# A change to a kernel

A Trainium2 kernel in raw Bass. Each change is traced through the code before it is run; then its result is given, and at the end why.

## The inputs

From the reference program:

~~~python
D_MODEL = 1024
BATCH = 1
SEQ = 512
DEPTH = 1
N_HEADS = 8
QK_NOPE_DIM = 64
QK_ROPE_DIM = 32
V_HEAD_DIM = 64
Q_LORA_RANK = 256
KV_LORA_RANK = 128
ATTN_WIDTH = N_HEADS * V_HEAD_DIM
CONV_WIDTH = 512
CONV_K = 3
N_BRANCH = 2
BRANCH_WIDTH = 512
D_FF = 2816
N_SUB = 3
ROPE_THETA = 10000.0
Q_BLOCK = 128
EPS = 1e-6
IN_COLS = Q_LORA_RANK + KV_LORA_RANK + QK_ROPE_DIM + 3 * CONV_WIDTH + N_BRANCH * D_MODEL
GRID_W = 64
CTX_LEN = 256
D_FOURIER = 256
FOURIER_GROUPS = 4
D_CONV = 256
CONV_WIDTH_2 = 31
N_NA_HEADS = 8
NA_HEAD_DIM = 64
D_NA = N_NA_HEADS * NA_HEAD_DIM
WIN_ROWS = 8
WIN_COLS = 16
QKV_START = D_FOURIER + 2 * D_CONV
KV_START = QKV_START + D_NA
D_IN = QKV_START + 3 * D_NA
D_MIX = D_FOURIER + D_CONV + D_NA
D_FF_2 = 4 * D_MODEL
N_MOD = 6
RMS_EPS = 1e-6
LN_EPS = 1e-5
_drawn_inputs = setup_inputs
def setup_inputs(seed=0):
    out = dict(first_inputs(seed))
    for name, value in second_inputs(seed + 1).items():
        if name != "x":
            out[name + "_2"] = value
    return out
def setup_inputs(seed=0):
    import zlib
    import numpy as np
    out = dict(_drawn_inputs(seed))
    spreads = {}
    factors = {'b_ada': 2.979,
     'q_a_norm': 8.0,
     'kv_a_norm': 8.0,
     'q_norm_nope': 8.0,
     'k_norm_nope': 8.0,
     'q_norm_rope': 8.0,
     'k_norm_rope': 8.0,
     'norm1_g_2': 4.511,
     'conv_dw_b_2': 30.781,
     'conv_norm_g_2': 20.909,
     'conv_norm_b_2': 49.707,
     'conv_pw_b_2': 44.007,
     'na_rpb_2': 8.0,
     'norm2_g_2': 3.664}
    for name, (base, spread) in spreads.items():
        noise = np.random.default_rng([zlib.crc32(name.encode()), seed]).standard_normal(out[name].shape)
        drawn = base * np.exp(spread * noise) if base else spread * noise
        out[name] = __import__('jax').numpy.asarray(drawn.astype(out[name].dtype))
    for name, factor in factors.items():
        out[name] = (out[name] * factor).astype(out[name].dtype)
    return out
~~~

## The kernel

This version passes the check below. Parts that the changes do not touch are left out, as marked.

~~~python
import numpy as np
import concourse.bass as bass
from concourse import mybir
from contextlib import ExitStack, contextmanager
F32 = mybir.dt.float32
F32R = mybir.dt.float32r
I32 = mybir.dt.int32
ALU = mybir.AluOpType
ACT = mybir.ActivationFunctionType
AX = mybir.AxisListType
P = 128
D = 1024
KC = D // P
S = 512
TT = S // P
CTX = 256
FF = 2816
EPS, LN_EPS = 1e-6, 1e-5
H = 8
DN, DR, DV = 64, 32, 64
DQ = DN + DR
QR, KR = 256, 128
CW, CK = 512, 3
COLS, ROWS = 64, 8
WIN = 16
QC = 16
KW = 32
NEAR = (0, QC // 2, QC // 2 + WIN, 2 * WIN)
VARIANT = (0, 1, 1, 2)
RPB_R, RPB_C = 2 * ROWS - 1, 2 * WIN - 1
SPAN = (ROWS - 1) * RPB_C + KW + WIN
BIAS_BANKS = (2, 3, 5)
SPAN_IN = SPAN - SPAN % 16
CW2, CK2 = 256, 31
PAD2 = CK2 // 2
DH = 64
NEG = -1e30
ROUND = 1.5 * 2.0 ** 23
HALF_TURN = float(np.float32(np.pi)) - 2.0 ** -22
TURN = (6.28125, 0.0019354820251464844, -1.7484555314695172e-07)
RING = 4
LEAD = 3
STRIP = KC * P
GEM = 256
GEM_RING = 4
FOLD = GEM // 32
FFN_PARTS = [(0, 8), (8, 8), (16, 6)]
FFN_STRIPS = sum(2 * n + KC for _, n in FFN_PARTS)
U_FFN0 = 0
U_LATENT = U_FFN0 + FFN_STRIPS
U_CONV = U_LATENT + 4
U_GATE = U_CONV + 12
U_BRANCH = U_GATE + 16
U_OUT = U_BRANCH + KC
U_FFN1 = U_OUT + KC
U_CTX = U_FFN1 + FFN_STRIPS
U_IN2 = U_CTX + 8
U_OUT2 = U_IN2 + 18
U_MLP = U_OUT2 + KC
MLP_PARTS = 4
STRIPS = U_MLP + MLP_PARTS * 2 * KC
V_NORM, V_N1G, V_N2G, V_FIN = 0, 24, 32, 40
V_QA, V_KVA, V_DWB, V_LNG, V_LNB, V_PWB, V_CONV, V_ROWS = 48, 50, 51, 53, 55, 57, 59, 71
# ... lines 64 to 66 left out
class Tally:
    def __init__(self, sem):
        self.sem, self.n, self.it, self.per, self.start = sem, 0, None, 0, 0
    def enter(self, it, per):
        self.it, self.per, self.start = it, per, self.n
    def leave(self, times):
        assert self.n == self.start + self.per, (self.sem, self.n, self.start, self.per)
        self.n, self.it = self.start + self.per * times, None
    def add(self, k=1):
        self.n += k
        return self.n if self.it is None else self.it * self.per + self.n
@contextmanager
def loop(eng, times, *tallies):
    if times == 1:
        yield 0
        return
    with eng.Fori(0, times) as it:
        for t, per in tallies:
            t.enter(it, per)
        yield it
        for t, per in tallies:
            t.leave(times)
def block_pair_kernel(nc, a, out):
    with ExitStack() as ctx:
        place = [(nc.sbuf_base + 63) // 64 * 64]
        def sb(name, shape, dt=F32, over=None):
            size = int(np.prod(shape[1:])) * 4
            offset = place[0] if over is None else over
            if over is None:
                place[0] += (size + 63) // 64 * 64
            t = nc.alloc_sbuf_tensor_at(name, shape, dt, offset=offset)
            where[name] = offset
            return t
        where = {}
        X = sb("X", [P, KC * S])
        H_HI = sb("H_HI", [P, KC * S], F32R)
        H_LO = sb("H_LO", [P, KC * S], F32R)
        place[0] += 64
        A_HI = sb("A_HI", [P, KC * S], F32R)
        A_LO = sb("A_LO", [P, KC * S], F32R)
        RAW = sb("RAW", [P, RING * STRIP])
        W_HI = sb("W_HI", [P, RING * STRIP], F32R)
        W_LO = sb("W_LO", [P, RING * STRIP], F32R)
        COL1 = sb("COL1", [P, V_ROWS + 1])
        CRAW = sb("CRAW", [P, 3 * KC])
        COL2 = sb("COL2", [P, M_CTX])
        COL3 = sb("COL3", [P, 2 * CK2])
        CSIL = sb("CSIL", [P, 3 * KC])
        IDENT = sb("IDENT", [P, P])
        ONES = sb("ONES", [P, P])
        FLIP = sb("FLIP", [P, P])
        SUM32 = sb("SUM32", [P, 32])
        MOD = sb("MOD", [P, M_COLS])
        AMOD = sb("AMOD", [P, A_COLS])
        GHALF = sb("GHALF", [P, 3 * KC])
        CONST = sb("CONST", [P, 4])
        STAT = sb("STAT", [P, 256])
        FOLDED = sb("FOLDED", [P, M_COLS * 4])
        SQ = sb("SQ", [P, 2 * S])
        UN = sb("UN", [P, 2 * S])
        NRM = sb("NRM", [P, 4 * S], over=where["SQ"])
        RINV = sb("RINV", [P, S])
        DIAG = sb("DIAG", [P, S], over=where["RINV"])
        RMS = sb("RMS", [P, 2 * TT])
        SG = sb("SG", [P, 2 * S], over=where["SQ"])
        HF = sb("HF", [P, 2 * S], over=where["UN"])
        SSUM = sb("SSUM", [P, S])
        scratch = place[0]
        assert scratch + 60 * 1024 <= nc.sbuf_usable_end, (scratch, nc.sbuf_usable_end)
        GBUF = sb("GBUF", [P, GEM_RING * KC * GEM], over=scratch)
        GACC = sb("GACC", [P, 2 * GEM], over=scratch + GEM_RING * KC * GEM * 4)
        PBUF = sb("PBUF", [P, 3 * KC * GEM], over=scratch + 35 * 1024)
        GTURN = sb("GTURN", [P, GEM], over=where["GACC"] + 2 * GEM * 4)
        GATES = sb("GATES", [P, 2 * KC * S], over=scratch)
        XV = sb("XV", [P, 4 * S], over=scratch)
        UPAD = S + CK - 1
        UB = sb("UB", [P, 4 * UPAD], over=scratch + 4 * S * 4)
        QTOK = sb("QTOK", [P, TT * H * DQ], over=scratch + 2 * KC * S * 4)
        KTOK = sb("KTOK", [P, TT * H * DQ], over=where["QTOK"] + TT * H * DQ * 4)
        KRF = sb("KRF", [DR, S], over=where["QTOK"])
        V = sb("V", [P, TT * H * DV], over=where["QTOK"])
        small = [where["KTOK"] + TT * H * DQ * 4]
        def small_sb(name, shape, dt=F32):
            t = sb(name, shape, dt, over=small[0])
            small[0] += (int(np.prod(shape[1:])) * 4 + 31) // 32 * 32
            assert small[0] <= nc.sbuf_usable_end
            return t
        POS = small_sb("POS", [P, TT], I32)
        FREQ = small_sb("FREQ", [P, DR // 2])
        HEADW = small_sb("HEADW", [P, 2 * DN + 2 * DR])
        KRT = small_sb("KRT", [P, TT * DR])
        CAUSAL = small_sb("CAUSAL", [P, P])
        ANGLE = small_sb("ANGLE", [P, 3 * TT * DR // 2])
        COS = small_sb("COS", [P, TT * DR // 2])
        SIN = small_sb("SIN", [P, TT * DR // 2])
        UQ = sb("UQ", [P, 2 * H * DQ], over=where["A_HI"])
        CKVT = sb("CKVT", [P, S], over=where["A_HI"] + 2 * H * DQ * 4)
        UKV = sb("UKV", [P, H * (DN + DV)], over=where["A_LO"])
        CQT = sb("CQT", [P, 2 * S], over=where["A_LO"] + H * (DN + DV) * 4)
        QT = sb("QT", [DQ, H * S], over=where["H_HI"])
        KT = sb("KT", [DQ, H * S], over=where["H_LO"])
        PROB = sb("PROB", [P, 4 * S], over=where["V"] + TT * H * DV * 4)
        PT = sb("PT", [P, 3 * S], over=where["PROB"] + 4 * S * 4)
        assert where["PT"] + 3 * S * 4 <= where["KTOK"] + TT * H * DQ * 4
        TQ0 = sb("TQ0", [P, H * DQ], over=where["SQ"])
        TQ1 = sb("TQ1", [P, H * DQ], over=where["UN"])
        CTOK = sb("CTOK", [P, 2 * D], over=scratch + 51 * 1024)
        C_HI = sb("C_HI", [P, KC * CTX], F32R, over=scratch + 35 * 1024)
        C_LO = sb("C_LO", [P, KC * CTX], F32R, over=scratch + 43 * 1024)
        KEYS = S + CTX
        KT2 = sb("KT2", [P, 4 * KEYS], over=scratch)
        QZ = sb("QZ", [P, 8 * S], over=scratch + 12 * 1024)
        VT = sb("VT", [P, 2 * TT * ROWS * KW], over=scratch + 28 * 1024)
        VW = sb("VW", [P, 8 * H * DH], over=scratch + 36 * 1024)
        VTC = sb("VTC", [P, 4 * CTX], over=scratch + 52 * 1024)
        VC = sb("VC", [P, 2 * H * DH], over=scratch + 56 * 1024)
        MASK = sb("MASK", [P, 3 * KW], over=scratch + 60 * 1024)
        assert scratch + 60 * 1024 + 3 * KW * 4 <= nc.sbuf_usable_end
        TCOS = sb("TCOS", [P, TT * S], over=where["A_HI"])
        TSIN = sb("TSIN", [P, TT * S], over=where["A_LO"])
        UT = sb("UT", [P, 2 * S], over=where["A_HI"] + 4 * S * 4)
        FT = sb("FT", [P, 2 * S], over=where["A_HI"] + 4 * S * 4)
        ACC = sb("ACC", [P, 2 * S], over=where["A_HI"] + 6 * S * 4)
        CPAD = S + CK2 - 1
        CV = sb("CV", [P, 2 * CPAD], over=where["A_LO"] + 4 * S * 4)
        DFEAT = sb("DFEAT", [P, 2 * P], over=where["CV"] + 2 * CPAD * 4 // 64 * 64 + 64)
        WF = sb("WF", [P, 2 * 2 * P], over=where["DFEAT"] + 2 * P * 4)
        assert where["WF"] + 4 * P * 4 <= where["A_LO"] + KC * S * 4
        PW = sb("PW", [P, 2 * CW2], over=where["RINV"])
        BIAS = sb("BIAS", [P, 3 * H * ROWS * KW], over=where["H_HI"])
        RPB = sb("RPB", [P, H * SPAN_IN + 16], over=where["H_LO"] + 4 * S * 4)
        assert where["RPB"] + H * SPAN_IN * 4 + 64 == where["A_HI"]
        CSQ = sb("CSQ", [P, 2 * S], over=where["CV"])
        UC = sb("UC", [P, TT * S], over=where["SQ"])
        PT2 = sb("PT2", [P, 3 * S], over=where["RPB"])
        PROB2 = sb("PROB2", [P, 4 * S], over=where["SQ"])
        XTOK = sb("XTOK", [P, TT * D], over=where["A_HI"])
        ROWS1 = sb("ROWS1", [V_ROWS, P], over=where["A_LO"])
        ROWS2 = sb("ROWS2", [M_CTX, P], over=where["A_LO"] + 512)
        ROWS3 = sb("ROWS3", [2 * CK2, P], over=where["A_LO"] + 1024)
        GROW = sb("GROW", [1, 3 * GEM], over=where["A_LO"] + 2048)
        YT = sb("YT", [P, KC * S], over=where["H_HI"])
        YTOK = sb("YTOK", [P, TT * D], over=where["A_HI"])
        bank = [ctx.enter_context(nc.psum_tensor(f"bank{i}", [P, S], F32)) for i in range(8)]
        def sem(name):
            return ctx.enter_context(nc.semaphore(name))
        raw_in = [sem(f"raw_in{i}") for i in range(RING)]
# ... lines 214 to 303 left out
        ft_act = sem("ft_act")
        ft_dve = sem("ft_dve")
        rpb_turned = sem("rpb_turned")
        bias_ready = sem("bias_ready")
        vw_turned = sem("vw_turned")
        vw_act = sem("vw_act")
        vw_dve = sem("vw_dve")
        mix_done = sem("mix_done")
        mix_hi = sem("mix_hi")
        y_ready = sem("y_ready")
        y_turned = sem("y_turned")
        y_scaled = sem("y_scaled")
        ytok_act = sem("ytok_act")
        ytok_dve = sem("ytok_dve")
        out_done = sem("out_done")
        def chunk(t, k, n=S):
            return t[:, bass.ds(k * n, n)]
        def heads(t):
            return t.rearrange("p (h d) -> p h d", h=H)
        def soft(n, i):
            return STAT[:, 128 + n % 4 * 3 + i:128 + n % 4 * 3 + i + 1]
        def by_rows(t):
            return t.rearrange("p (r j c) -> p j r c", r=ROWS, j=TT)
        def by_tiles(t):
            return t.rearrange("p (j r c) -> p j r c", j=TT, r=ROWS)
        def window_values(n):
            if n >= 8:
                return chunk(VC, n - 8)
            c, half = n // 2, n % 2
            return VW[:, half * 4 * S:(half + 1) * 4 * S].rearrange("p (t f) -> p t f", t=4)[:, :, c * P:(c + 1) * P]
        def window_bank(n):
            b = bank[4 + n % 4][:, :]
            return b if n >= 8 else b.rearrange("p (t f) -> p t f", t=4)
        def strip_of(t, slot):
            return t[:, slot * STRIP:(slot + 1) * STRIP]
        def rows_of(w):
            return w.rearrange("(k p) n -> p k n", p=P)
        w13 = [rows_of(a["ffn_w13"][0, f]) for f in range(2)]
        w2 = [rows_of(a["ffn_w2"][0, f]) for f in range(2)]
        w_in, w_out = rows_of(a["w_in"][0]), rows_of(a["w_out"][0])
        w_branch = rows_of(a["w_branch"][0].rearrange("g k d -> (g k) d"))
        w_ada, ada_2 = rows_of(a["w_ada"][0]), rows_of(a["ada_w_2"][0])
        w_in2, w_out2 = rows_of(a["w_in_2"][0]), rows_of(a["w_out_2"][0])
        w_mlp1, w_mlp2 = rows_of(a["mlp_w1_2"][0]), rows_of(a["mlp_w2_2"][0])
        def gem_ffn0(seq):
            return lambda it, g: it * GEM_RING + (seq + g)
        def gem_up1(part):
            def tile(it, g):
                return it * 2 + (T_ADA + g // 2 + (4 * part if g % 2 else 8 + 8 * part))
            return tile
        def gem_down1(part):
            return lambda it, g: T_ADA + 12 + 8 * part + g
        GEM_PLAN = [[(8, gem_ffn0(8), 4, gem_ffn0(16)), (8, gem_ffn0(20), 4, gem_ffn0(28)), (4, gem_ffn0(32), 0, None)],
                    [(8, gem_up1(0), 4, gem_down1(0)), (8, gem_up1(1), 4, gem_down1(1)), (0, None, 0, None)]]
        GEM_AFTER = (0, 2, 4, 6)
        def up_turn(ups, chunks):
            return 2 if not ups else GEM_RING if ups == chunks else chunks
        T_ADA = 9 * D // GEM
        T_2 = T_ADA + 6 * D // GEM
        rpb = nc.dram_tensor("rpb_padded", (2 * WIN + H * RPB_R * RPB_C,), F32, kind="Internal").ap()
# ... lines 364 to 366 left out
        def _(sp):
            def load_strip(u, slot, src):
                dst = strip_of(RAW, slot)[:, 0:src.shape[1] * src.shape[2]]
                sp.wait_ge(lo_ready, u + 1)
                sp.dma_start(dst.rearrange("p (k n) -> p k n", k=src.shape[1]), src).then_inc(raw_in[slot], 16)
            def load_gem(slot, src):
                dst = GBUF[:, slot * KC * GEM:(slot + 1) * KC * GEM].rearrange("p (k n) -> p k n", k=KC)
                sp.dma_start(dst, src).then_inc(gem_in[slot], 16)
            def load_strips(u0, count, src):
                with loop(sp, count // RING) as it:
                    for j in range(RING):
                        load_strip(it * RING + (u0 + j), (u0 + j) % RING, src(it * RING + j))
            def load_gem_after(slot, seq, src):
                sp.wait_ge(gem_done, seq - (GEM_RING - 1))
                load_gem(slot, src)
            def load_ffn(u, f, seq, w13, w2, src):
                for part, (c0, chunks) in enumerate(FFN_PARTS):
                    ups, tile_up, downs, tile_down = GEM_PLAN[f][part]
                    per = up_turn(ups, chunks)
                    def turn(it, first=0):
                        for j in range(2 * per):
                            col = (it * per + (j // 2 + c0)) * P + (j % 2) * FF
                            if j >= first:
                                load_strip(it * 2 * per + (u + j), (u + j) % RING, w13[:, :, bass.ds(col, P)])
                            if ups and j % 2 and j // 2 < GEM_RING:
                                load_gem_after(j // 2, it * GEM_RING + (seq + j // 2), src(tile_up(it, j // 2)))
                    if u == U_FFN0:
                        turn(0, LEAD)
                        for it in range(1, chunks // per):
                            turn(it)
                    else:
                        with loop(sp, chunks // per) as it:
                            turn(it)
# ... lines 400 to 406 left out
            def rows(dst, names):
                at = 0
                for name in names:
                    v = a[name]
                    flat = v.rearrange(" ".join("abc"[:len(v.shape)]) + " -> (" + " ".join("abc"[:len(v.shape)]) + ")") if len(v.shape) > 1 else v
                    n = int(np.prod(v.shape)) // P
                    sp.dma_start(dst[at:at + n, :], flat.rearrange("(r p) -> r p", p=P)).then_inc(rows_in, 16)
                    at += n
            def ada(t):
                return w_ada[:, :, bass.ds(t * GEM, GEM)]
            def ada2(t):
                return ada_2[:, :, bass.ds((t - T_ADA) * GEM, GEM)]
            with nc.allow_non_contiguous_dma(reason="1024 numbers, 8 to a partition"):
                for i, name in enumerate(("c", "c_2", "c_ctx_2")):
# ... lines 421 to 448 left out
            for name, n in (("q_norm_nope", DN), ("k_norm_nope", DN), ("q_norm_rope", DR), ("k_norm_rope", DR)):
                sp.dma_start(HEADW[:, at:at + n], a[name].to_broadcast([P, n])).then_inc(head_in, 16)
                at += n
            for j, cols in enumerate((P, P, P, DR)):
# ... lines 453 to 467 left out
            load_ffn(U_FFN1, 1, T_ADA, w13[1], w2[1], ada2)
            load_strips(U_CTX, 8, lambda m: w_in2[:, :, bass.ds(m * P + 10 * P, P)])
            for s, col in enumerate(IN2_COLS):
                load_strip(U_IN2 + s, (U_IN2 + s) % RING, w_in2[:, :, col:col + P])
                if s == 8:
# ... lines 473 to 479 left out
                    sp.dma_start(PW[:, :].rearrange("p (k n) -> p k n", k=2), rows_of(a["conv_pw_w_2"][0])).then_inc(table_in, 16)
            load_strips(U_OUT2, RING, lambda m: w_out2[:, :, bass.ds(m * P, P)])
            sp.wait_ge(strip_done, U_OUT2 + RING)
            sp.wait_ge(rpb_in, 16 * 3)
            for r in range(ROWS):
                src = bass.AP(rpb.tensor, r * RPB_C, [[1, QC], [RPB_R * RPB_C, H], [1, SPAN_IN]])
                sp.dma_start(RPB[r * QC:(r + 1) * QC, 0:H * SPAN_IN].rearrange("p (h c) -> p h c", h=H), src).then_inc(table_in, 16)
            load_strips(U_OUT2 + RING, RING, lambda m: w_out2[:, :, bass.ds((m + RING) * P, P)])
            for part in range(MLP_PARTS):
                u = U_MLP + 2 * KC * part
                load_strips(u, KC, lambda m: w_mlp1[:, :, bass.ds(m * P + part * D, P)])
                load_strips(u + KC, KC, lambda m: w_mlp2[:, part * KC:(part + 1) * KC, bass.ds(m * P, P)])
            for t in range(TT):
                sp.wait_ge(ytok_act, t + 1)
# ... lines 494 to 497 left out
        def _(pool):
# ... lines 499 to 501 left out
            pool.memset(CONST[:, 1:2], LN_EPS).then_inc(const_ready, 1)
            pool.memset(RPB[:, H * SPAN_IN:], 0.0)
            pool.memset(SSUM[:, :], 0.0).then_inc(pool_seq, 1)
            pool.wait_ge(pool_seq, 1)
# ... lines 506 to 520 left out
            def sum_squares(clear):
                if clear:
                    pool.wait_ge(stat_ready, clear)
                    pool.memset(SSUM[:, :], 0.0).then_inc(pool_seq, 1)
                    seq.add()
                pool.wait_ge(pool_seq, seq.n)
                for k in range(KC - 1):
                    pool.wait_ge(sq_ready, sq.add())
                    pool.tensor_tensor(SSUM[:, :], SSUM[:, :], SQ[:, k % 2 * S:(k % 2 + 1) * S], ALU.add).then_inc(pool_seq, 1)
                    pool.wait_ge(pool_seq, seq.add())
                    pool.sem_inc(sq_used, 1)
                sq.add()
            sum_squares(0)
            for norms in range(1, 4):
                sum_squares(norms)
            pool.wait_ge(stat_ready, 4)
            pool.memset(QZ[:, :], 0.0).then_inc(zeros_ready, 1)
            for norms in range(4, 6):
                sum_squares(norms)
        @block.tensor
        def _(pe):
            def wait_strip(u):
                pe.wait_ge(lo_ready, u + (1 + RING))
                pe.wait_ge(bank_free, u + 1)
            def products(dst, slot, blocks, hi, lo, n, cols=P, first=True, last=True):
                for i, (b, k) in enumerate(blocks):
                    w_hi = W_HI[:, slot * STRIP + b * cols:slot * STRIP + (b + 1) * cols]
                    w_lo = W_LO[:, slot * STRIP + b * cols:slot * STRIP + (b + 1) * cols]
                    x_hi, x_lo = hi[:, k * n:(k + 1) * n], lo[:, k * n:(k + 1) * n]
                    pe.matmul(dst, w_hi, x_hi, start=first and i == 0, stop=False)
                    pe.matmul(dst, w_hi, x_lo, start=False, stop=False)
                    mm = pe.matmul(dst, w_lo, x_hi, start=False, stop=last and i == len(blocks) - 1)
                return mm
            def strip(u, slot, hi, lo, chunks=KC, n=S, cols=P, each=None):
                wait_strip(u)
                for k in range(chunks):
                    if each is not None:
                        pe.wait_ge(each[0], each[1] + k + 1)
                    mm = products(bank[slot][0:cols, 0:n], slot, [(k, k)], hi, lo, n, cols,
                                  first=k == 0, last=k == chunks - 1)
                mm.then_inc(strip_done, 1)
            def strips(u0, count, hi, lo, chunks=KC, n=S, each=None):
                with loop(pe, count // RING) as it:
                    for j in range(RING):
                        strip(it * RING + (u0 + j), (u0 + j) % RING, hi, lo, chunks, n, each=each if j == 0 else None)
            def first_strips(u0, hi, lo, each):
                for j in range(LEAD):
                    wait_strip(u0 + j)
                slots = [(u0 + j) % RING for j in range(LEAD)]
                for k in range(KC):
                    at = [slice(s * STRIP + k * P, s * STRIP + (k + 1) * P) for s in slots]
                    pe.wait_ge(each[0], each[1] + k + 1)
                    for s, cut in zip(slots, at):
                        pe.matmul(bank[s][:, :], W_HI[:, cut], chunk(hi, k), start=k == 0, stop=False)
                        pe.matmul(bank[s][:, :], W_LO[:, cut], chunk(hi, k), start=False, stop=False)
                    pe.wait_ge(each[2], each[3] + k + 1)
                    for s, cut in zip(slots, at):
                        mm = pe.matmul(bank[s][:, :], W_HI[:, cut], chunk(lo, k), start=False, stop=k == KC - 1)
                        if k == KC - 1:
                            mm.then_inc(strip_done, 1)
            def new_strips(u0, count, hi, lo, each):
                first_strips(u0, hi, lo, each)
                strip(u0 + LEAD, (u0 + LEAD) % RING, hi, lo)
                strips(u0 + RING, count - RING, hi, lo)
            sq, sq_last, diag = Tally(sq_used), Tally(sq_ready), Tally(diag_ready)
            h, nhi, alo = Tally(h_ready), Tally(nhi_ready), Tally(alo_ready)
            h.n = alo.n = 2
            pe.sem_inc(strip_done, RING)
            def keep_warm(count, b=7):
                for _ in range(count):
                    pe.matmul(bank[b][:, 0:P], IDENT[:, :], ONES[:, :], start=True, stop=True)
            def stat(b=4, warm=4):
                pe.wait_ge(sq_used, sq.add(KC - 1))
                for t in range(TT):
                    pe.matmul(bank[b][:, t:t + 1], SSUM[:, t * P:(t + 1) * P], ONES[:, 0:1], start=t == 0, stop=False)
                keep_warm(warm)
                pe.wait_ge(sq_ready, sq_last.add(KC))
                for t in range(TT):
                    mm = pe.matmul(bank[b][:, t:t + 1], SQ[:, S + t * P:S + (t + 1) * P], ONES[:, 0:1], start=False, stop=t == TT - 1)
                mm.then_inc(stat_ready, 1)
            def spread(warm=4):
                keep_warm(warm)
                for t in range(TT):
                    pe.wait_ge(diag_ready, diag.add())
                    mm = pe.matmul(bank[4][:, t * P:(t + 1) * P], ONES[:, :], DIAG[:, t * P:(t + 1) * P], start=True, stop=True)
                mm.then_inc(rinv_ready, 1)
                keep_warm(2 * warm)
            def fold(c0, c1, tiles):
                pe.wait_ge(gem_done, tiles)
                for r in range(4):
                    mm = pe.matmul(bank[5][32 * r:32 * r + 32, c0:c1], SUM32[:, :],
                                   FOLDED[:, 4 * c0 + r:4 * c1:4], start=True, stop=True)
                mm.then_inc(mod_summed, 1)
            def normed():
                return nhi_ready, nhi.add(KC) - KC, h_ready, h.add(KC) - KC
            def widened(chunks):
                return alo_ready, alo.add(chunks) - chunks
            def ffn(u, after_up, after_down):
                for i, (_, chunks) in enumerate(FFN_PARTS):
                    if i == 0:
                        new_strips(u, 2 * chunks, H_HI, H_LO, normed())
                    else:
                        strips(u, 2 * chunks, H_HI, H_LO)
                    u += 2 * chunks
                    after_up[i]()
                    strips(u, KC, A_HI, A_LO, chunks, each=widened(chunks))
                    u += KC
                    after_down[i]()
# ... lines 629 to 658 left out
            def mixer1():
# ... lines 660 to 702 left out
                def scores(n, dst):
                    h, i = n // TT, n % TT
                    pe.matmul(dst[:, 0:(i + 1) * P], QT[:, h * S + i * P:h * S + (i + 1) * P], KT[:, h * S:h * S + (i + 1) * P],
                              start=True, stop=False)
                    return pe.matmul(dst[:, i * P:(i + 1) * P], IDENT[:, :], CAUSAL[:, :], start=False, stop=True)
                def make_values(step):
                    if step != 3:
                        return
                    for n in range(2 * H, 2 * H + TT):
                        t = n - 2 * H
                        pe.wait_ge((turn_act, turn_dve)[n % 2], n // 2 - 1)
                        pe.matmul(bank[4 + n % 4][:, :], CKVT[:, t * P:(t + 1) * P],
                                  UKV[:, :].rearrange("p (h d) -> p h d", h=H)[:, :, DN:], start=True, stop=True).then_inc(turned, 1)
                    pe.wait_ge(turn_act, H + TT // 2)
                    pe.wait_ge(turn_dve, H + TT // 2)
                attend(0, scores, lambda n: n % TT + 1, PROB, PT,
                       lambda n, k: V[:, (k * H + n // TT) * DV:(k * H + n // TT + 1) * DV], make_values)
                with loop(pe, KC // RING) as it:
                    for j in range(RING):
# ... lines 722 to 724 left out
                        products(bank[slot][:, :], slot, [(k, k) for k in range(4)], A_HI, A_LO, S)
                        products(bank[4 + slot][:, :], slot, [(k, k) for k in range(4, KC)], A_HI, A_LO, S).then_inc(strip_done, 1)
                new_strips(U_OUT, KC, H_HI, H_LO, (mhi_ready, 0, mlo_ready, 0))
            def context():
                fold(M_CTX, M_COLS, T_2)
                pe.wait_ge(ctx_ready, 2)
                for i, b in enumerate((4, 6, 7, 5)):
                    if b == 5:
                        pe.wait_ge(ctx_mod, 1)
                    for k in (2 * i, 2 * i + 1):
                        for t in range(2):
                            mm = pe.transpose(bank[b][:, k % 2 * CTX + t * P:k % 2 * CTX + (t + 1) * P],
                                              CTOK[:, t * D + k * P:t * D + (k + 1) * P], IDENT[:, :])
                    mm.then_inc(ctx_turned, 1)
# ... lines 739 to 746 left out
                def turn_values(c):
                    for n in (2 * c, 2 * c + 1):
                        if n >= 4:
                            pe.wait_ge((vw_act, vw_dve)[n % 2], n // 2 - 1)
                        for i in range(4):
                            tile = n % 2 * 4 + i
                            mm = pe.transpose(bank[4 + n % 4][:, i * P:(i + 1) * P],
                                              VT[:, (c % 2 * 8 + tile) * P:(c % 2 * 8 + tile + 1) * P], IDENT[:, :])
                        mm.then_inc(vw_turned, 1)
# ... lines 756 to 783 left out
                def over_tokens(c, tiles=range(TT)):
                    for t in tiles:
                        for i, table in enumerate((TCOS, TSIN)):
                            at = t * S + (2 * c + i) * P
                            mm = pe.matmul(bank[c][:, :], UC[:, at:at + P], chunk(table, t), start=t + i == 0, stop=t + i == TT)
                    if tiles[-1] == TT - 1:
                        mm.then_inc(ft_done, 1)
                def turn_biases(heads):
                    for h in heads:
                        if h >= 3:
                            pe.wait_ge(bias_ready, h - 2)
                        pe.matmul(bank[BIAS_BANKS[h % 3]][:, 0:SPAN], FLIP[:, :], RPB[:, h * SPAN_IN:h * SPAN_IN + SPAN],
                                  start=True, stop=True).then_inc(rpb_turned, 1)
# ... lines 797 to 809 left out
                def make_outputs(step):
                    if step == 3:
                        pe.wait_ge(act_ready, 2)
                        for i, (w, x) in enumerate(((PW, ACC), (WF, FT))):
                            for m in range(2):
                                for c in range(2):
                                    mm = pe.matmul(bank[4 + 2 * i + m][:, :], w[:, (2 * c + m) * P:(2 * c + m + 1) * P], chunk(x, c),
                                                   start=c == 0, stop=c == 1)
                                mm.then_inc(mix_done, 1)
                        pe.wait_ge(mixed, 6)
                    if step == 5:
                        pe.wait_ge(mixed, 8)
                def scores(n, dst):
                    h, j = n // TT, n % TT
                    c = h // 2
                    if n == 1:
                        pe.wait_ge(ft_dve, 1)
                    if n == 2:
                        pe.wait_ge(bias_ready, H)
                    q = QZ[:, h * S + j * P:h * S + (j + 1) * P]
                    near = KT2[:, c * KEYS:c * KEYS + S].rearrange("p (r c) -> p r c", r=ROWS)[:, :, NEAR[j]:NEAR[j] + KW]
                    pe.matmul(dst[:, 0:CTX], q, near, start=True, stop=True)
                    return pe.matmul(dst[:, CTX:], q, KT2[:, c * KEYS + S:(c + 1) * KEYS], start=True, stop=True)
                def values(n, k):
                    h, j = n // TT, n % TT
                    if k < 2:
                        return VW[:, ((2 * j + k) * H + h) * DH:((2 * j + k) * H + h + 1) * DH]
                    return VC[:, ((k - 2) * H + h) * DH:((k - 2) * H + h + 1) * DH]
# ... lines 838 to 856 left out
            def turn_back(half):
                for t in range(TT):
                    if t == TT - 1 and half:
                        pe.wait_ge(std_ready, 6)
                    for k in range(4 * half, 4 * half + 4):
                        if t == 0:
                            pe.wait_ge(y_ready, k + 1)
                        mm = pe.transpose(bank[4 - 4 * half + t][:, k % 4 * P:(k % 4 + 1) * P],
                                          YT[:, k * S + t * P:k * S + (t + 1) * P], IDENT[:, :])
                    mm.then_inc(y_turned, 1)
            def nothing():
                pass
            def modulate(i):
                pe.wait_ge(pe_gem_in[i], 16)
                for k in range(KC):
                    mm = pe.matmul(bank[(6, 7, 5)[i]][0:1, 0:GEM], CSIL[:, C_1 + k:C_1 + k + 1],
                                   PBUF[:, (i * KC + k) * GEM:(i * KC + k + 1) * GEM], start=k == 0, stop=k == KC - 1)
                mm.then_inc(pe_gem_done, 1)
# ... lines 875 to 911 left out
        def _(act):
            def split_hi(u, slot, turn):
                act.wait_ge(raw_in[slot], turn * 16 + 16)
                act.wait_ge(strip_done, u + 1)
                act.activation(strip_of(W_HI, slot), strip_of(RAW, slot), ACT.Copy).then_inc(hi_ready, 1)
            def split_next(u0, it, j):
                u = u0 + j + LEAD
                if not isinstance(it, int) or it * RING + u < STRIPS:
                    split_hi(it * RING + u, u % RING, it + u // RING)
            silu, ahi, un = Tally(silu_ready), Tally(ahi_ready), Tally(un_ready)
            std, nhi, hsum = Tally(stat_ready), Tally(nhi_ready), Tally(head_sum)
            def square(k, j):
                act.activation(SQ[:, j * S:(j + 1) * S], chunk(X, k), ACT.Square).then_inc(sq_ready, 1)
            def token_rms(b=4):
                act.wait_ge(stat_ready, std.add())
                act.activation(RMS[:, 0:TT], bank[b][:, 0:TT], ACT.Sqrt, bias=CONST[:, 0:1], scale=1.0 / D).then_inc(std_ready, 1)
            def norm(shift, between=None):
                for k in range(KC):
                    act.wait_ge(un_ready, un.add())
                    act.activation(chunk(H_HI, k), chunk(NRM, k % 4), ACT.Identity,
                                   bias=MOD[:, shift + k:shift + k + 1]).then_inc(nhi_ready, 1)
                    if between is not None and k % 2:
                        between(k // 2)
            def ffn_up(u0, chunks):
                with loop(act, chunks // 2) as it:
                    for p in range(2):
                        split_next(u0, it, 2 * p)
                        split_next(u0, it, 2 * p + 1)
                        g = u0 + 2 * p
                        act.wait_ge(strip_done, it * RING + (g + 1 + RING))
                        act.activation(SG[:, p * S:(p + 1) * S], bank[g % RING][:, :], ACT.Silu).then_inc(silu_ready, 1)
                        act.wait_ge(bank_free, it * RING + (g + 2 + RING))
                        act.activation(chunk(A_HI, it * 2 + p), HF[:, p * S:(p + 1) * S], ACT.Copy).then_inc(ahi_ready, 1)
            def down(u0, squares):
                if squares:
# ... lines 947 to 978 left out
            def mixer1():
# ... lines 980 to 1027 left out
                def values():
                    for n in range(2 * H, 2 * H + TT, 2):
                        act.wait_ge(turned, n + 1)
                        act.activation(chunk(V, n - 2 * H), bank[4 + n % 4][:, :], ACT.Copy).then_inc(turn_act, 1)
                attend(0, lambda n: (n % TT + 1) * P, PROB, PT,
                       lambda c, src: act.activation(chunk(A_HI, c), src, ACT.Copy), values)
                with loop(act, KC // RING) as it:
                    for j in range(RING):
                        split_next(U_BRANCH, it, j)
                        act.wait_ge(merged, it * RING + (j + 1))
                        act.activation(chunk(H_HI, it * RING + j), UN[:, j % 2 * S:(j % 2 + 1) * S], ACT.Copy).then_inc(mhi_ready, 1)
                down(U_OUT, 2 * (KC - 1))
            def mixer2():
                act.wait_ge(gem_done, T_2)
                def context_strip(s):
                    split_next(U_CTX, 0, s)
                    act.wait_ge(strip_done, U_CTX + s + 1 + RING)
                    dst = KT2[:, s * KEYS + S:(s + 1) * KEYS] if s < 4 else chunk(VTC, s - 4, CTX)
                    act.activation(dst, bank[(U_CTX + s) % RING][:, 0:CTX], ACT.Copy).then_inc(bank_free, 1)
# ... lines 1047 to 1051 left out
                def turned_values(n):
                    act.wait_ge(vw_turned, n + 1)
                    act.activation(window_values(n), window_bank(n), ACT.Copy).then_inc(vw_act, 1)
# ... lines 1055 to 1101 left out
                def outputs():
                    for i, m in enumerate((2, 3, 0, 1)):
                        act.wait_ge(mix_done, i + 1)
                        if m < 2:
                            ins = act.activation(chunk(A_HI, m), bank[4 + i][:, :], ACT.Copy)
                        else:
                            ins = act.activation(chunk(A_HI, m), bank[4 + i][:, :], ACT.Identity,
                                                 bias=COL1[:, V_PWB + m - 2:V_PWB + m - 1])
                        ins.then_inc(mix_hi, 1)
# ... lines 1111 to 1142 left out
            for u in range(LEAD):
                act.wait_ge(raw_in[u], 16)
                act.activation(strip_of(W_HI, u), strip_of(RAW, u), ACT.Copy).then_inc(hi_ready, 1)
            for i in range(3):
                act.wait_ge(pe_gem_done, i + 1)
# ... lines 1148 to 1185 left out
        def _(dve):
            seq = Tally(dve_seq)
            def after(ins):
                ins.then_inc(dve_seq, 1)
                dve.wait_ge(dve_seq, seq.add())
            def split_lo(u, slot):
                dve.wait_ge(hi_ready, u + 1)
                dve.tensor_tensor(strip_of(W_LO, slot), strip_of(RAW, slot), strip_of(W_HI, slot).bitcast(F32),
                                  ALU.subtract).then_inc(lo_ready, 1)
            def split_next(u0, it, j, per=RING):
                u = u0 + j + LEAD
                if not isinstance(it, int) or it * per + u < STRIPS:
                    split_lo(it * per + u, u % RING)
# ... lines 1199 to 1203 left out
            gem_of = [Tally(gem_in[i]) for i in range(GEM_RING)]
            def gem_tile(slot, vec, at):
                g = GBUF[:, slot * KC * GEM:(slot + 1) * KC * GEM]
                acc = GACC[:, 0:GEM], GACC[:, GEM:]
# ... lines 1208 to 1220 left out
                return dve.tensor_reduce(FOLDED[:, bass.ds(at * FOLD, FOLD)],
                                         GTURN[:, :].rearrange("p (b i) -> p b i", i=32), AX.X, ALU.add)
            def gem_step(slot, seq_no, vec, at, also=None):
                dve.wait_ge(gem_in[slot], gem_of[slot].add(16))
                if not isinstance(seq_no, int) or seq_no:
                    dve.wait_ge(gem_done, seq_no)
                if also is not None:
                    after(gem_tile(slot, also, at + (T_2 - T_ADA)))
                gem_tile(slot, vec, at).then_inc(gem_done, 1)
            summed = [0]
            def mod_columns(c0, c1, bias):
                summed[0] += 1
                dve.wait_ge(mod_summed, summed[0])
                after(dve.tensor_tensor(MOD[:, c0:c1], bank[5][:, c0:c1], COL2[:, bias:bias + c1 - c0], ALU.add))
            def factors(dst, scale, weight):
                return dve.scalar_tensor_tensor(out=AMOD[:, dst:dst + KC], in0=MOD[:, scale:scale + KC], scalar=1.0,
                                                in1=COL1[:, weight:weight + KC], op0=ALU.add, op1=ALU.mult)
            def half_gate(i):
                return dve.tensor_scalar(GHALF[:, i * KC:(i + 1) * KC], MOD[:, i * 24 + 16:i * 24 + 24], 0.5, None, ALU.mult)
            def token_factors():
                dve.wait_ge(std_ready, std.add())
                after(dve.reciprocal(RMS[:, TT:], RMS[:, 0:TT]))
                for t in range(TT):
                    dve.tensor_scalar(DIAG[:, t * P:(t + 1) * P], IDENT[:, :], RMS[:, TT + t:TT + t + 1], None,
                                      ALU.mult).then_inc(diag_ready, 1)
            def norm(factor, shift, between=None):
                dve.wait_ge(rinv_ready, rinv.add())
                start = h_own.n
                def normed(k):
                    if k >= 4:
                        dve.wait_ge(h_ready, start + k - 3)
                    dve.scalar_tensor_tensor(out=chunk(NRM, k % 4), in0=chunk(X, k), scalar=AMOD[:, factor + k:factor + k + 1],
                                             in1=bank[4][:, :], op0=ALU.mult, op1=ALU.mult).then_inc(un_ready, 1)
                normed(0)
                normed(1)
                for k in range(KC):
                    dve.wait_ge(nhi_ready, nhi.add())
                    dve.scalar_tensor_tensor(out=chunk(H_LO, k), in0=chunk(NRM, k % 4), scalar=MOD[:, shift + k:shift + k + 1],
                                             in1=chunk(H_HI, k).bitcast(F32), op0=ALU.add, op1=ALU.subtract).then_inc(h_ready, 1)
                    h_own.add()
                    if k + 2 < KC:
# ... lines 1262 to 1264 left out
            def ffn_up(u0, chunks, ups, seq_no, vec, tile, also):
# ... lines 1266 to 1268 left out
                with loop(dve, chunks // per, (silu, per), (ahi, per), (alo_own, per), *gem) as it:
                    for c in range(per):
# ... lines 1271 to 1280 left out
                        dve.tensor_tensor(chunk(A_LO, it * per + c), HF[:, p * S:(p + 1) * S],
                                          chunk(A_HI, it * per + c).bitcast(F32), ALU.subtract).then_inc(alo_ready, 1)
                        if ups and c < GEM_RING:
                            gem_step(c, it * GEM_RING + (seq_no + c), vec, tile(it, c), also if c % 2 else None)
# ... lines 1285 to 1304 left out
            def ffn(u, f, seq_no, vec, gate0, also, after_up, after_down):
                for part, (_, chunks) in enumerate(FFN_PARTS):
                    ups, tile_up, downs, tile_down = GEM_PLAN[f][part]
                    ffn_up(u, chunks, ups, seq_no, vec, tile_up, also)
                    after_up[part]()
                    u, seq_no = u + 2 * chunks, seq_no + ups
                    down(u, GHALF, gate0, seq_no, vec, tile_down, GEM_AFTER if downs else ())
                    after_down[part]()
                    u, seq_no = u + KC, seq_no + downs
# ... lines 1314 to 1332 left out
            def mixer1():
                token_factors()
                norm(A_1 + KC, 24)
                for j in range(4):
# ... lines 1337 to 1339 left out
                    dve.tensor_copy((CQT[:, 0:S], CQT[:, S:2 * S], CKVT[:, :], KRF[:, :])[j],
                                    bank[(U_LATENT + j) % RING][0:cols, :]).then_inc(bank_free, 1)
                ub = [UB[:, j * UPAD:(j + 1) * UPAD] for j in range(4)]
                for j in range(4):
# ... lines 1344 to 1403 left out
                def over_heads(ap, heads=H):
                    return ap.unsqueeze(1).to_broadcast([P, heads, ap.shape[1]])
                def over_features(ap, n):
                    return ap.unsqueeze(2).to_broadcast([P, ap.shape[1], n])
                def scaled(x, inv, w):
                    after(dve.tensor_tensor(x, x, over_features(inv, x.shape[2]), ALU.mult))
                    after(dve.tensor_tensor(x, x, over_heads(w, x.shape[1]), ALU.mult))
                def rotated(x, t, tmp):
                    heads = x.shape[1]
                    cos, sin = (over_heads(chunk(z, t, DR // 2), heads) for z in (COS, SIN))
                    x1, x2 = x[:, :, 0:DR // 2], x[:, :, DR // 2:]
                    m = [tmp[:, i * heads * DR // 2:(i + 1) * heads * DR // 2].rearrange("p (h d) -> p h d", h=heads) for i in range(4)]
                    dve.tensor_tensor(m[0], x1, cos, ALU.mult)
                    dve.tensor_tensor(m[1], x2, sin, ALU.mult)
                    dve.tensor_tensor(m[2], x2, cos, ALU.mult)
                    after(dve.tensor_tensor(m[3], x1, sin, ALU.mult))
                    dve.tensor_tensor(x1, m[0], m[1], ALU.subtract)
                    after(dve.tensor_tensor(x2, m[2], m[3], ALU.add))
# ... lines 1422 to 1446 left out
                def values():
                    for n in range(2 * H + 1, 2 * H + TT, 2):
                        dve.wait_ge(turned, n + 1)
                        dve.tensor_copy(chunk(V, n - 2 * H), bank[4 + n % 4][:, :]).then_inc(turn_dve, 1)
# ... lines 1451 to 1477 left out
                def convolve(count):
                    for c, t in taps[:count]:
                        tap, v = COL3[:, 2 * t + c:2 * t + c + 1], cv[c][:, t:t + S]
                        if t == 0:
                            ins = dve.tensor_scalar(chunk(ACC, c), v, tap, COL1[:, V_DWB + c:V_DWB + c + 1], ALU.mult, ALU.add)
                        else:
                            ins = dve.scalar_tensor_tensor(out=chunk(ACC, c), in0=v, scalar=tap, in1=chunk(ACC, c),
                                                           op0=ALU.mult, op1=ALU.add)
                        after(ins)
                        if t == CK2 - 1:
                            dve.sem_inc(conv_ready, 1)
                    del taps[:count]
                def turned_values(n):
                    dve.wait_ge(vw_turned, n + 1)
                    dve.tensor_copy(window_values(n), window_bank(n)).then_inc(vw_dve, 1)
# ... lines 1493 to 1518 left out
                def biases(heads):
                    for h in heads:
                        dve.wait_ge(rpb_turned, h + 1)
                        span = bank[BIAS_BANKS[h % 3]][:, 0:SPAN]
                        for v in range(3):
                            first = WIN - v * WIN // 2
                            ins = dve.tensor_tensor(chunk(BIAS, v * H + h, ROWS * KW).rearrange("p (k c) -> p k c", k=ROWS),
                                                    bass.AP(span.tensor, span.offset + first, [span.ap[0], [RPB_C, ROWS], [1, KW]]),
                                                    MASK[:, v * KW:(v + 1) * KW].unsqueeze(1).to_broadcast([P, ROWS, KW]), ALU.add)
                        ins.then_inc(bias_ready, 1)
# ... lines 1529 to 1536 left out
                def outputs():
                    for i, m in enumerate((2, 3, 0, 1)):
                        dve.wait_ge(mix_hi, i + 1)
                        lo, hi = chunk(A_LO, m), chunk(A_HI, m).bitcast(F32)
                        if m < 2:
                            ins = dve.tensor_tensor(lo, bank[4 + i][:, :], hi, ALU.subtract)
                        else:
                            ins = dve.scalar_tensor_tensor(out=lo, in0=bank[4 + i][:, :], scalar=COL1[:, V_PWB + m - 2:V_PWB + m - 1],
                                                           in1=hi, op0=ALU.add, op1=ALU.subtract)
                        ins.then_inc(mixed, 1)
                def biased(n, scores):
                    h, j = n // TT, n % TT
                    return dve.tensor_tensor(scores[:, 0:ROWS * KW], scores[:, 0:ROWS * KW],
                                             chunk(BIAS, VARIANT[j] * H + h, ROWS * KW), ALU.add)
# ... lines 1551 to 1572 left out
            def nothing():
                pass
            def first_gate():
                mod_columns(16, 24, 16)
                after(half_gate(0))
            def mixer_modulation():
                mod_columns(24, 64, 24)
                factors(A_1 + KC, 24 + KC, V_NORM + KC)
                after(factors(A_1 + 2 * KC, 48 + KC, V_NORM + 2 * KC))
            def last_gate():
                mod_columns(64, M_2, 64)
                after(half_gate(2))
            def second_modulation():
                mod_columns(M_2, M_CTX, M_2)
                factors(A_2, M_2 + KC, V_N1G)
                after(factors(A_2 + KC, M_2 + 4 * KC, V_N2G))
            def context_rms():
                dve.wait_ge(ctx_std, 1)
                after(dve.reciprocal(STAT[:, 204:206], STAT[:, 200:202]))
                for j in range(2):
                    dve.tensor_scalar(CTOK[:, j * D:(j + 1) * D], CTOK[:, j * D:(j + 1) * D], STAT[:, 204 + j:205 + j], None,
                                      ALU.mult).then_inc(ctx_ready, 1)
# ... lines 1595 to 1638 left out
_INS = ["x", "c", "positions", "w_ada", "b_ada", "norm_w", "ffn_w13", "ffn_w2", "w_in", "q_a_norm", "w_uq", "kv_a_norm",
# ... lines 1640 to 1643 left out
def constants():
# ... lines 1645 to 1657 left out
    return {
        "rope_freq": np.tile(f.astype(np.float32), (P, 1)),
# ... lines 1660 to 1664 left out
def kernel(**inputs):
# ... lines 1666 to 1670 left out
    for name, v in {**given, **constants()}.items():
        arrays[f"in_{name}"] = v
        aps[name] = nc.dram_tensor(f"in_{name}", v.shape, mybir.dt.from_np(v.dtype), kind="ExternalInput").ap()
    out = nc.dram_tensor("out_0", (1, S, D), F32, kind="ExternalOutput").ap()
# ... lines 1675 to 1678 left out
~~~

## The check

Each version is built for the chip and then run in the instruction-level simulator with its race detector on. The run must end, and the outputs must be finite and agree with the reference within bounds. A version can fail by a data race, a semaphore race, a deadlock, NaN or inf, wrong values, a read of memory that it has not written, or a refusal by the build. The simulator fills memory that was never written with NaN and refuses most reads of bytes that still belong to an earlier tile.

## Change 1, to the kernel above

~~~diff
--- before.py
+++ after.py
@@ -41,6 +41,8 @@
 RING = 4
 LEAD = 3
 STRIP = KC * P
+HS = S + 4
+WS = STRIP + 4
 GEM = 256
 GEM_RING = 4
 FOLD = GEM // 32
@@ -99,14 +101,13 @@
             return t
         where = {}
         X = sb("X", [P, KC * S])
-        H_HI = sb("H_HI", [P, KC * S], F32R)
-        H_LO = sb("H_LO", [P, KC * S], F32R)
-        place[0] += 64
+        H_HI = sb("H_HI", [P, KC * HS], F32R)
+        H_LO = sb("H_LO", [P, KC * HS], F32R)
         A_HI = sb("A_HI", [P, KC * S], F32R)
         A_LO = sb("A_LO", [P, KC * S], F32R)
         RAW = sb("RAW", [P, RING * STRIP])
-        W_HI = sb("W_HI", [P, RING * STRIP], F32R)
-        W_LO = sb("W_LO", [P, RING * STRIP], F32R)
+        W_HI = sb("W_HI", [P, RING * WS], F32R)
+        W_LO = sb("W_LO", [P, RING * WS], F32R)
         COL1 = sb("COL1", [P, V_ROWS + 1])
         CRAW = sb("CRAW", [P, 3 * KC])
         COL2 = sb("COL2", [P, M_CTX])
@@ -195,7 +196,7 @@
         PW = sb("PW", [P, 2 * CW2], over=where["RINV"])
         BIAS = sb("BIAS", [P, 3 * H * ROWS * KW], over=where["H_HI"])
         RPB = sb("RPB", [P, H * SPAN_IN + 16], over=where["H_LO"] + 4 * S * 4)
-        assert where["RPB"] + H * SPAN_IN * 4 + 64 == where["A_HI"]
+        assert where["RPB"] + H * SPAN_IN * 4 + 64 <= where["A_HI"]
         CSQ = sb("CSQ", [P, 2 * S], over=where["CV"])
         UC = sb("UC", [P, TT * S], over=where["SQ"])
         PT2 = sb("PT2", [P, 3 * S], over=where["RPB"])
@@ -316,8 +317,10 @@
         ytok_act = sem("ytok_act")
         ytok_dve = sem("ytok_dve")
         out_done = sem("out_done")
+        def stride(t, n):
+            return HS if t is H_HI or t is H_LO else n
         def chunk(t, k, n=S):
-            return t[:, bass.ds(k * n, n)]
+            return t[:, bass.ds(k * stride(t, n), n)]
         def heads(t):
             return t.rearrange("p (h d) -> p h d", h=H)
         def soft(n, i):
@@ -335,7 +338,8 @@
             b = bank[4 + n % 4][:, :]
             return b if n >= 8 else b.rearrange("p (t f) -> p t f", t=4)
         def strip_of(t, slot):
-            return t[:, slot * STRIP:(slot + 1) * STRIP]
+            at = slot * (STRIP if t is RAW else WS)
+            return t[:, at:at + STRIP]
         def rows_of(w):
             return w.rearrange("(k p) n -> p k n", p=P)
         w13 = [rows_of(a["ffn_w13"][0, f]) for f in range(2)]
@@ -544,9 +548,9 @@
                 pe.wait_ge(bank_free, u + 1)
             def products(dst, slot, blocks, hi, lo, n, cols=P, first=True, last=True):
                 for i, (b, k) in enumerate(blocks):
-                    w_hi = W_HI[:, slot * STRIP + b * cols:slot * STRIP + (b + 1) * cols]
-                    w_lo = W_LO[:, slot * STRIP + b * cols:slot * STRIP + (b + 1) * cols]
-                    x_hi, x_lo = hi[:, k * n:(k + 1) * n], lo[:, k * n:(k + 1) * n]
+                    w_hi = W_HI[:, slot * WS + b * cols:slot * WS + (b + 1) * cols]
+                    w_lo = W_LO[:, slot * WS + b * cols:slot * WS + (b + 1) * cols]
+                    x_hi, x_lo = chunk(hi, k, n), chunk(lo, k, n)
                     pe.matmul(dst, w_hi, x_hi, start=first and i == 0, stop=False)
                     pe.matmul(dst, w_hi, x_lo, start=False, stop=False)
                     mm = pe.matmul(dst, w_lo, x_hi, start=False, stop=last and i == len(blocks) - 1)
@@ -568,7 +572,7 @@
                     wait_strip(u0 + j)
                 slots = [(u0 + j) % RING for j in range(LEAD)]
                 for k in range(KC):
-                    at = [slice(s * STRIP + k * P, s * STRIP + (k + 1) * P) for s in slots]
+                    at = [slice(s * WS + k * P, s * WS + (k + 1) * P) for s in slots]
                     pe.wait_ge(each[0], each[1] + k + 1)
                     for s, cut in zip(slots, at):
                         pe.matmul(bank[s][:, :], W_HI[:, cut], chunk(hi, k), start=k == 0, stop=False)
~~~

### Trace

1. Hunks in order.
- Constants: `HS = S + 4` = 516 and `WS = STRIP + 4` = 1028.
- Allocation: `H_HI`, `H_LO` become `KC * HS` wide; `place[0] += 64` goes; `W_HI`, `W_LO` become `RING * WS` wide. Every later offset moves.
- The `RPB` assert changes from `==` to `<=`.
- `stride` is new; `chunk` uses it as its step.
- `strip_of` steps by `WS` except for `RAW`.
- `products`: weight cuts step by `WS`, activations go through `chunk`.
- `first_strips`: weight cuts step by `WS`.
- No semaphore, bank or wait changes.

2. Sizes. `H_HI`: 8*516*4 = 16512 bytes, a multiple of 64; it was 16384. `W_HI`: 4*1028*4 = 16448, also a multiple of 64; it was 16384. Growth: 2*128 - 64 + 2*64 = 320 bytes. Each chunk starts at a multiple of 2064 bytes and each slot at a multiple of 4112, both multiples of 16, so fp32 and F32R element alignment holds.

3. Is there room? The printed buffers before `scratch` are added up.
- Large ones: X 16384, H 33024, A 32768, RAW 16384, W 32896, together 131456.
- Small ones rounded to 64: COL1 320, CRAW 128, COL3 256, CSIL 128, three squares 1536, SUM32 128, GHALF 128, CONST 64, STAT 1024, SQ and UN 8192, RINV 2048, RMS 64, SSUM 2048, together 16064.
- `M_CTX`, `M_COLS`, `A_COLS` are defined in omitted lines. Tile arithmetic suggests 120 and 136 (T_2 = 60 tiles of 2 columns, plus 8 context tiles), and 40 to 48 for `A_COLS`: COL2 512, MOD 576, FOLDED 2176, AMOD 192, together 3456.

The sum is 150976. The tightest printed limit is `MASK`: 150976 + 61440 + 384 = 212800. The Trainium skill's SBUF page gives 224 KiB active less 16 KiB of descriptor scratch, about 208 KiB = 212992. That leaves 192 bytes, less any extra rounded-up base. The estimate fits, but `nc.sbuf_base`, `nc.sbuf_usable_end` and the three column counts are not printed, so a small risk of refusal remains.

4. Layout asserts. `SPAN` = 7*31 + 32 + 16 = 265 and `SPAN_IN` = 256. `RPB` starts at H_LO + 8192 and its checked end is H_LO + 8192 + 8192 + 64 = H_LO + 16448. `A_HI` is now H_LO + 16512, so `<=` holds. `BIAS` is 6144*4 = 24576 bytes from `H_HI`, ending at H_LO + 8064, below `RPB`. QT, KT and YT need 16384 bytes each and fit. The scratch overlays keep their relative places.

5. Is the activation step consistent between writer and reader? ACT writes `chunk(H_HI, k)` in `norm`, DVE writes `chunk(H_LO, k)`, and PE reads `chunk(hi, k, n)`. For k = 0, 3, 7 all start at float 0, 1548, 3612. The last ends at 4124 of 4128. `t is H_HI` tests the object itself, and `new_strips(u, 2 * chunks, H_HI, H_LO, normed())` hands that object down. A_HI and C_HI miss the test and keep step n, 512 or 256. The mixer's `chunk(H_HI, it * RING + j)` multiplies a loop value by 516; at it = 1, j = 3 that is chunk 7, the same place. `YT`, `QT`, `KT` are other objects at step S, and `turn_back` reads `YT[:, k * S + t * P:...]` to match.

6. Weights. `strip_of(W_HI, 3)` starts at 3084 and ends at 4108 of 4112. `products` reads slot 3, block 7 at 3084 + 896 = 3980 to 4108. `first_strips` cuts `s * WS + k * P`, equal to this. For the 32-column latent strip, block b is at slot*WS + 32b, within the packed data that `load_strip` places at the strip's start. `RAW` keeps step 1024 in both `load_strip` and `strip_of`. DVE's `split_lo` pairs RAW and W_LO of equal 1024 width. The four pad floats are read by no printed line.

7. The removed 64 bytes had a use. `pool.memset(RPB[:, H * SPAN_IN:], 0.0)` zeroes H_LO bytes 16384 to 16448. That zone lay outside `H_LO`. Now chunk 7 spans bytes 14448 to 16496, so DVE's write of `chunk(H_LO, 7)` destroys the zeros. Who reads them? `RPB[:, h * SPAN_IN:h * SPAN_IN + SPAN]` with h = 7 reads floats 1792 to 2056, nine beyond 2048. These nine now hold H_LO residuals. They have been written and are finite, so the read is neither of unwritten bytes nor of NaN.

8. Do the nine columns reach a result? `turn_biases` is a product with `FLIP`, which mixes partitions and not columns, so columns 0 to 255 stay clean. `biases` reads column first + 31k + c with first = 16, 8, 0. For v = 0, k = 7, column 256 needs c = 23; queries 0 to 15 with a 16-wide window clamped at 0 reach at most key 22, column 255. For v = 1, the window of query q is c from q to q + 15, at most 30, so column 225 + 30 = 255; c = 31 is outside. For v = 2 the largest column is 217 + 31 = 248. The columns from 256 on are therefore outside every window and get `MASK`. Heads 0 to 6 show this too: their columns 256 to 264 are the start of the next head's block, not their own continuation. The fill of `MASK` is in omitted lines; `NEG = -1e30` is the value available for it, and adding a small residual to that leaves it about -1e30. The old zeros only had to be finite.

9. Is the new write-write overlap ordered? Pool's tail memset has no increment of its own; the next is `pool.memset(SSUM[:, :], 0.0).then_inc(pool_seq, 1)`. The Trainium skill's GPSIMD page says a core starts the next instruction after finishing its share of the last one, and that an instruction completes when all eight cores are done. The SSUM completion thus implies the tail memset on every core. From there: `pool.wait_ge(pool_seq, seq.n)` in `sum_squares`, later `pool.sem_inc(sq_used, 1)`, PE's `pe.wait_ge(sq_used, ...)`, `stat_ready`, ACT's `std_ready`, DVE's `diag_ready`, PE's `rinv_ready`, and DVE's wait before `norm` writes `H_LO`. The order holds.

10. Is PE's tail read ordered with chunk 7's writes? PE waits for `h_ready` or `mlo_ready` on chunk 7 before using it, so the write precedes the later bias matmul. The next write of chunk 7, in the norm after the mixer, follows DVE's `dve.wait_ge(rpb_turned, h + 1)` for h = 7. The RPB DMA itself still waits `strip_done` at `U_OUT2 + RING`, which with the initial RING means every IN2 strip has finished reading `H_LO`; its bytes end at 16384.

11. Shifted chunks against aliases. Chunk k of `H_HI` now overlaps heads k and k + 1 of `QT`. The writes follow `merged`, which depends on branch strips that PE runs after `attend`, so all QT and KT reads precede them. A strip reads all eight chunks, so a shift inside the buffer does not bring its last read later.

12. Weighing. No printed reader or writer is left on the old step, and the 192-byte estimated margin is the only unseen threat besides direct indexing in omitted lines (parts of mixer1, mixer2, mlp, down). The riskiest new access is the h = 7 read of `RPB` beyond 2048, now H_LO data; it closes on `MASK[:, v * KW:(v + 1) * KW]` covering columns from 256 on. Forecast: the version should pass; a refusal for space is the likeliest alternative.

Verdict before the run: it passes the check (chance of passing: 80 in 100).

### Result

The version read memory that it had not written, or went out of bounds.

~~~text
RuntimeError: Attempt to read data for sbuf tensor RPB_130 (id: 87) accessed memory that's potentially conflicting with
  - H_LO_51 (line 99, 
~~~

## Trying a fix

The message refuses a read of `RPB` because its memory conflicts with `H_LO`; the text is cut after `H_LO_51 (line 99, `. `turn_biases` reads 265 columns from column 1792 for h = 7, so columns 2048 to 2056 come from the 16-float tail that `pool.memset(RPB[:, H * SPAN_IN:], 0.0)` zeroes once at the start. With `RPB` at H_LO + 8192 the tail lies at H_LO + 16384 to 16448. Chunk 7 of `H_LO` now ends at 16496, so each norm overwrites the tail after the memset, and the table DMA rewrites only columns below 2048. Widening `H_LO` to `KC * HS` set this off. The tail needs bytes of its own until mixer2. Ending the table body exactly at the end of `H_LO`, with the 64-byte gap restored, supplies them without a later memset or new waits.

~~~diff
--- before.py
+++ after.py
@@ -104,4 +104,5 @@
         H_HI = sb("H_HI", [P, KC * HS], F32R)
         H_LO = sb("H_LO", [P, KC * HS], F32R)
+        place[0] += 64
         A_HI = sb("A_HI", [P, KC * S], F32R)
         A_LO = sb("A_LO", [P, KC * S], F32R)
@@ -196,6 +197,6 @@
         PW = sb("PW", [P, 2 * CW2], over=where["RINV"])
         BIAS = sb("BIAS", [P, 3 * H * ROWS * KW], over=where["H_HI"])
-        RPB = sb("RPB", [P, H * SPAN_IN + 16], over=where["H_LO"] + 4 * S * 4)
-        assert where["RPB"] + H * SPAN_IN * 4 + 64 <= where["A_HI"]
+        RPB = sb("RPB", [P, H * SPAN_IN + 16], over=where["H_LO"] + KC * HS * 4 - H * SPAN_IN * 4)
+        assert where["RPB"] + H * SPAN_IN * 4 + 64 == where["A_HI"]
         CSQ = sb("CSQ", [P, 2 * S], over=where["CV"])
         UC = sb("UC", [P, TT * S], over=where["SQ"])
~~~

`RPB` starts at H_LO + 8320, its tail occupies 16512 to 16576, and `A_HI` starts at 16576, so neither `H_LO` nor `A_HI` touches the zeros. `BIAS` ends at H_LO + 8064, and `PT2` moves with `RPB` to end at 14464. The total grows by 64 bytes, which cuts the trace's estimated margin from 192 to 128. A space refusal or a fault later in mixer2, likely in a left-out line, remains possible, but a pass is likelier. Chance of passing: 86 in 100.

The patched version was refused by the build.

~~~text
AssertionError: SBUF tensor MASK_119 [228992, 229376) overlaps the runtime-reserved last 8 bytes [229368, 229376) of each SBUF partition; it must end at or below offset 229368
  line 1680, in kernel: block_pair_kernel(nc, aps, out)
  line 185, in block_pair_kernel: MASK = sb("MASK", [P, 3 * KW], over=scratch + 60 * 1024)
  line 99, in sb: t = nc.alloc_sbuf_tensor_at(name, shape, dt, offset=offset)
~~~

### A second try, on top of the first

The run does not yet show whether the first patch cures the `RPB` conflict: it fell short on space, before any simulation. The message puts `MASK` at 228992 to 229376, over the reserved last 8 bytes, with 229368 as the limit. `MASK` sits at scratch + 60 * 1024 and takes 384 bytes. Change 1 alone ended it at 229312, 56 bytes below the limit; the restored `place[0] += 64` moved it 64 bytes up, 8 too far. The gap must stay, because the zero tail needs its own bytes, so another 64-byte step has to go. `sb` rounds each buffer to 64: `GHALF` holds 24 floats, 96 bytes, in a step of 128, and `CONST` holds 16 bytes in a step of its own. Placing `CONST` in the unused 32 bytes after `GHALF` frees one step without sharing any data byte.

~~~diff
--- before.py
+++ after.py
@@ -122,5 +122,5 @@
         AMOD = sb("AMOD", [P, A_COLS])
         GHALF = sb("GHALF", [P, 3 * KC])
-        CONST = sb("CONST", [P, 4])
+        CONST = sb("CONST", [P, 4], over=where["GHALF"] + 3 * KC * 4)
         STAT = sb("STAT", [P, 256])
         FOLDED = sb("FOLDED", [P, M_COLS * 4])
~~~

`CONST` takes bytes 96 to 112 of the 128-byte step of `GHALF`, beyond its last float. `STAT` and everything after it move down 64 bytes, so `scratch` returns to its place in change 1, which was built, and `MASK` ends at 229312. The `RPB` tail still lies between `H_LO` and `A_HI`. The remaining risk is a second fault in mixer2 or later that the refused read hid, or a left-out line tied to the old places. Chance of passing: 88 in 100.

The patched version passed the check.

The run confirms the layout: nothing refuses the read of the tail, and the space fits again. It does not test the `CONST` hunk alone, and the patched version was not run on a chip. The patch cures the fault by giving the zeros bytes of their own, with no added wait. It gives up the removal of the gap; both wider strides stay. No printed assert guards `CONST` if `GHALF` grows past 96 bytes.

## Why change 1 failed

The check's stated rule decides: most reads of bytes that still belong to another buffer are refused, whatever their values, and this one was. Before the change the 64-byte gap kept the tail outside its neighbours. The second rule, from the build, is that no tensor may enter the reserved end of a partition. A chip would likely be unharmed by the first fault (not run): the bytes are finite and ordered, and heads 0 to 6 already hold the next head's values in those columns.

The trace in hindsight. Step 7 reached the place and closed it wrongly: "so the read is neither of unwritten bytes nor of NaN." It tested two conditions of the check and omitted the third, a read of bytes that still belong to another tile.

Step 8 then answered a question of values. "The old zeros only had to be finite" is sound for the result but not for the check, which also needs the bytes written last under `RPB`. Step 12 repeated this by closing its riskiest access on `MASK`.

Step 4 accepted `<=` because it held, without asking what the old `==` protected: a tail lying exactly in the 64 spare bytes. The patched version restores that `==`.

Step 3 gave its 192 bytes as an estimate, less any extra base. The first try's build shows the true room after change 1: 56 bytes, so restoring the gap alone could not fit.

Step 11 has a small slip: chunk 0 of `H_HI` overlaps only head 0 of `QT`, and chunk 7 only head 7, which changes nothing there.

To carry over. When a buffer grows or a reserved gap before the next one goes, recompute which overlaid buffer's bytes it now covers, and check that each later read finds bytes last written under its own name; harmless values do not satisfy a checker that tracks ownership. Recount the total space when the gap is put back.
